# A change to a kernel

A Trainium2 kernel in raw Bass. Each change is traced through the code before it is run; then its result is given, and at the end why.

## The inputs

From the reference program:

~~~python
D_MODEL = 1024
BATCH = 1
SEQ = 512
DEPTH = 2
HEAD_DIM = 64
ROPE_THETA = 10000.0
NORM_EPS = 1e-6
Q_BLOCK = 128
NEG_INF = -1e30
FORCE_SELECT = 1e9
NSA_HEADS = 8
NSA_KV_GROUPS = 2
NSA_HEADS_PER_GROUP = NSA_HEADS // NSA_KV_GROUPS
NSA_CMP_LEN = 32
NSA_CMP_STRIDE = 16
NSA_SEL_LEN = 64
NSA_SEL_TOPK = 16
NSA_WINDOW = 512
NSA_BRANCHES = 3
MOBA_HEADS = 8
MOBA_BLOCK = 256
MOBA_TOPK = 3
MEM_LEN = 256
MEM_HEADS = 4
RET_HEADS = 4
RET_QK_DIM = D_MODEL // RET_HEADS
RET_V_DIM = 2 * D_MODEL // RET_HEADS
RET_CHUNK = 128
NSA_Q_W = NSA_HEADS * HEAD_DIM
NSA_KV_W = NSA_KV_GROUPS * HEAD_DIM
MOBA_W = MOBA_HEADS * HEAD_DIM
MEM_W = MEM_HEADS * HEAD_DIM
RET_QK_W = RET_HEADS * RET_QK_DIM
RET_V_W = RET_HEADS * RET_V_DIM
EVEN_SPLITS = (NSA_Q_W, NSA_KV_W, NSA_KV_W, NSA_KV_W, NSA_KV_W, NSA_KV_W, NSA_KV_W,
               NSA_BRANCHES * NSA_HEADS, NSA_Q_W,
               MOBA_W, MOBA_W, MOBA_W, MOBA_W,
               MEM_W, MEM_W)
DEPTH_2 = 1
ATT_HEADS = 8
def setup_inputs(seed=0):
    out = dict(first_inputs(seed))
    for name, value in second_inputs(seed + 1).items():
        if name != "x":
            out[name + "_2"] = value
    return out
def setup_inputs(seed=0):
    import zlib
    import numpy as np
    out = dict(_drawn_inputs(seed))
    spreads = {}
    factors = {'l0_norm_g': 6.254,
     'l0_nsa_gate_b': 6.514,
     'l0_cmp_pe_k': 8.0,
     'l0_cmp_pe_v': 9.9,
     'mem_norm_g': 8.0,
     'attn_sink_2': 64.0,
     'norm_ple_2': 2.945,
     'l1_norm_g': 8.0}
    for name, (base, spread) in spreads.items():
        noise = np.random.default_rng([zlib.crc32(name.encode()), seed]).standard_normal(out[name].shape)
        drawn = base * np.exp(spread * noise) if base else spread * noise
        out[name] = jnp.asarray(drawn.astype(out[name].dtype))
    for name, factor in factors.items():
        out[name] = (out[name] * factor).astype(out[name].dtype)
    return out
~~~

## The kernel

This version passes the check below. Parts that the changes do not touch are left out, as marked.

~~~python
from contextlib import ExitStack
import numpy as np
import concourse.bass as bass
from concourse import mybir
F32 = mybir.dt.float32
I32 = mybir.dt.int32
ALU = mybir.AluOpType
ACT = mybir.ActivationFunctionType
AX = mybir.AxisListType
P = 128
T = 512
TT = T // P
D = 1024
KD = D // P
# ... lines 15 to 25 left out
CONST = {}
VEC = {}
# ... lines 28 to 89 left out
def build(nc, a, out):
    es = ExitStack()
    with es:
# ... lines 93 to 106 left out
        hT = sb("hT", [P, KD, T])
        pos = sb("pos", [P, 2, T], I32)
        tabs = sb("tabs", [P, 2, T])
        cos, sin = tabs[:, 0, :], tabs[:, 1, :]
        arena = nc.sbuf_base
        fence = sb("arena", [P, NT, T])
        def at(name, tile, shape, dt=F32, skip=0):
            uses[name] = uses.get(name, 0) + 1
            name = name if uses[name] == 1 else f"{name}_{uses[name]}"
            return nc.alloc_sbuf_tensor_at(name, shape, dt, offset=arena + 4 * T * tile + skip)
        ring.extend(at(f"ring{i}", 8 * (i - RING), [P, SLOT]) for i in range(RING, 5))
        ring.append(hT[:, :, :].rearrange("p k n -> p (k n)"))
        def tiles(name, where):
            return [at(f"{name}{i}", t, [P, T])[:, :] for i, t in enumerate(where)]
        def con(name, i=None, n=None):
            at_, width = CONST[name]
            if i is not None:
                at_, width = at_ + i * n, n
            return cst[:, at_:at_ + width]
        def par(name, i=None):
            at_, width = VEC[name]
            return vec[:, at_:at_ + width] if i is None else vec[:, at_ + i:at_ + i + 1]
        ident = con("ident")
        ones = con("ones")
        stored = sem("stored")
        w_loaded = [sem(f"w_loaded{i}") for i in range(WIDE)]
        tiles_done = sem("tiles_done")
        act_evac = sem("act_evac")
        dve_evac = sem("dve_evac")
        act_self = sem("act_self")
        dve_self = sem("dve_self")
        pool_self = sem("pool_self")
        pe_self = sem("pe_self")
        squared, raw_ready, summed = sem("squared"), sem("raw_ready"), sem("summed")
        var_ready, root_ready = sem("var_ready"), sem("root_ready")
        turns_ready, tables_done = sem("turns_ready"), sem("tables_done")
        counts = {"tiles": 0, "act": 0, "dve": 0, "squared": 0, "raw": 0, "norms": 0, "summed": 0, "tables": 0}
        class Own:
            def __init__(self, s):
                self.s, self.n = s, 0
            def __call__(self, ins):
                self.n += 1
                ins.then_inc(self.s, 1)
                return self.n
            def wait(self, eng, n=None):
                if (n or self.n) > 0:
                    eng.wait_ge(self.s, n or self.n)
        actq, dveq, poolq, peq = Own(act_self), Own(dve_self), Own(pool_self), Own(pe_self)
        stream = []
        last_tile = {}
        issued = [0]
        def add_block(w, rows, c0, n):
            kt = rows // P
            assert kt * n <= SLOT
            stream.append((w[:, c0:c0 + n].rearrange("(k p) n -> p k n", p=P), kt, n))
            return len(stream) - 1
        def slot(j):
            e = j - EXP[0][0]
            if e < 0:
                return j % RING
            return (2, 3, 4, EXP[0][0] % RING, (EXP[0][0] + 1) % RING, 5)[e % WIDE]
        def block_ap(j):
            _, kt, n = stream[j]
            return ring[slot(j)][:, 0:kt * n].rearrange("p (k n) -> p k n", k=kt)
        EVEN = {}
        w = a["l0_w_in"]
        for name, c0, n in [("kv1", 512, 512), ("kv2", 1024, 280), ("nq", 0, 512), ("nz", 1304, 512),
                            ("mq", 1816, 512), ("mk", 2328, 512), ("mv", 2840, 512), ("mz", 3352, 512),
                            ("e", 3864, 512)]:
            EVEN[name] = add_block(w, D, c0, n)
        MK0 = add_block(a["l0_w_mem_kv"], D, 0, 512)
        MK1 = add_block(a["l1_w_mem_kv"], D, 0, 512)
        w = a["l0_w_out"]
        WO0 = []
        for c in range(4):
            WO0.append(len(stream))
            stream.append((w[:, c * 256:(c + 1) * 256], 10, 256))
        ODD = [add_block(a["l1_w_in"], D, c * 512, 512) for c in range(13)]
# ... lines 185 to 195 stand in the diff
        WO2 = [add_block(a["w_out_2"][0], D, c * 512, 512) for c in range(2)]
        EXP = []
        for p in range(NE // 2):
            blocks = []
            for w in ("w_exp_gate_2", "w_exp_up_2", "w_exp_down_2"):
                for half in range(2):
                    for e in range(2):
                        blocks.append(add_block(a[w][0, 2 * p + e, half * 512:(half + 1) * 512, :], 512, 0, D))
            EXP.append(blocks)
        WPL = add_block(a["w_ple_2"][0], 256, 0, 1024)
        WPG = [add_block(a["w_ple_gate_2"][0], D, c * 512, 512) for c in range(2)]
        def load_special(sp, j):
# ... lines 208 to 213 stand in the diff
                        sp.dma_start(dst[:, k, :].rearrange("p (i g d) -> p g i d", g=2, i=4)[:, g],
                                     view[:, k, :].rearrange("p (g i d) -> p g i d", g=2, i=4)[:, g]).then_inc(s, 16)
                return
            pairs = view[0:512, :].rearrange("(g i d) n -> g d i n", g=2, i=4)
            for g in range(2):
                sp.dma_start(dst[g * 64:(g + 1) * 64, 0:4, :], pairs[g]).then_inc(s, 16)
# ... lines 220 to 226 stand in the diff
            level[slot(j)] += 16 * (1 if j not in special else 3 if j in WO0 else 16 if j in paired else 2)
            loads_of[j] = level[slot(j)]
        def issue_blocks(sp, upto):
            while issued[0] < min(upto, len(stream)):
                j = issued[0]
                e = j - EXP[0][0]
                last = j - RING if e < 0 else j - WIDE if e >= WIDE else j - 5 if e in (3, 4) else -1
                if last >= 0:
                    sp.wait_ge(tiles_done, last_tile[last])
                if j in special:
                    load_special(sp, j)
                else:
                    sp.dma_start(block_ap(j), stream[j][0]).then_inc(w_loaded[slot(j)], 16)
                issued[0] += 1
        def wait_block(pe, j):
            pe.wait_ge(w_loaded[slot(j)], loads_of[j])
        class Jobs:
            def __init__(self, jobs, banks):
                self.jobs, self.banks, self.t0 = jobs, banks, counts["tiles"]
                self.order = sorted(range(len(jobs)), key=lambda n: (jobs[n].get("late", n), "late" in jobs[n], n))
                self.done_at, self.waited, self.mine = {}, set(), None
                for n in self.order:
                    counts[jobs[n]["eng"]] += 1
                    self.done_at[n] = (act_evac if jobs[n]["eng"] == "act" else dve_evac, counts[jobs[n]["eng"]])
                counts["tiles"] += len(jobs)
                for n, job in enumerate(jobs):
                    if job.get("block") is not None:
                        last_tile[job["block"]] = self.t0 + n + 1
                self.used = [j["block"] for j in jobs if j.get("block") is not None]
            def issue(self, sp, upto=None):
                if self.used and max(self.used) < EXP[0][0]:
                    issue_blocks(sp, upto or min(max(self.used) + RING + 1, EXP[0][0]))
            def out(self, n):
                return self.jobs[n]["out"](bank[self.banks[n % len(self.banks)]])
            def product(self, pe, n, lo=0, hi=99):
                job, nb = self.jobs[n], len(self.banks)
                if lo == 0:
                    if job.get("block") is not None and job["block"] not in self.waited:
                        self.waited.add(job["block"])
                        wait_block(pe, job["block"])
                    if n >= nb:
                        pe.wait_ge(*self.done_at[n - nb])
                    if job.get("after") is not None:
                        pe.wait_ge(*self.done_at[job["after"]])
                    for need in job.get("needs", ()):
                        pe.wait_ge(*need)
                if "columns" in job:
                    mm = job["columns"](pe, self.out(n))
                    hi = lo
                else:
                    mats = job["mats"]
                    hi = min(hi, len(mats))
                    for i in range(lo, hi):
                        if "ready" in job:
                            pe.wait_ge(*job["ready"][i])
                        if "mats_after" in job:
                            pe.wait_ge(*self.done_at[job["mats_after"][i]])
                        mm = pe.matmul(self.out(n), *mats[i], start=i == 0, stop=i == len(mats) - 1)
                    if hi < len(mats):
                        return
                mm.then_inc(tiles_done, 1)
            def take(self, eng, kind, n):
                job = self.jobs[n]
                if job["eng"] == kind:
                    if self.mine is not None and kind == "dve":
                        eng.wait_ge(*self.mine)
                    if kind == "dve":
                        self.mine = self.done_at[n]
                    eng.wait_ge(tiles_done, self.t0 + n + 1)
                    for m in job.get("with", ()):
                        eng.wait_ge(*self.done_at[m])
                    job["evac"](eng, self.out(n), actq if kind == "act" else dveq).then_inc(self.done_at[n][0], 1)
                if kind + "_then" in job:
                    job[kind + "_then"](eng, self.done_at[n])
        def run_products(jobs, begin=None, upto=None, end_sync=None):
            dense = Jobs(jobs, range(6))
            begin = begin or {}
            with nc.Block() as block:
                @block.sync
                def _(sp):
                    if "sync" in begin:
                        begin["sync"](sp)
                    dense.issue(sp, upto)
                    if end_sync is not None:
                        end_sync(sp)
                @block.tensor
                def _(pe):
                    for n in range(len(jobs)):
                        dense.product(pe, n)
                @block.scalar
                def _(act):
                    if "act" in begin:
                        begin["act"](act)
                    for n in dense.order:
                        dense.take(act, "act", n)
                @block.vector
                def _(dve):
                    if "dve" in begin:
                        begin["dve"](dve)
                    for n in dense.order:
                        dense.take(dve, "dve", n)
        def whole(b):
            return b[:, :]
        def to(dst, func=None, scale=1.0):
            def evac(eng, ps, own):
                if own is actq:
                    return eng.activation(dst, ps, func or ACT.Copy, scale=scale)
                if not isinstance(scale, float) or scale != 1.0:
                    return eng.tensor_scalar(dst, ps, scale, None, ALU.mult)
                return eng.tensor_copy(dst, ps)
            return evac
        def times(dst, factor, scale=None):
            def evac(dve, ps, own):
                if scale is None:
                    return dve.tensor_tensor(dst, ps, factor, ALU.mult)
                return dve.scalar_tensor_tensor(dst, ps, scale, factor, ALU.mult, ALU.mult)
            return evac
        def then_act(dst, func):
            def hook(act, done):
                act.wait_ge(*done)
                act.activation(dst, dst, func)
            return hook
        def fm_mats(j, c, src, n=P, kt=KD):
            wb = block_ap(j)
            return [(wb[:, k, c:c + n], src[:, k, :]) for k in range(kt)]
# ... lines 352 to 354 left out
        class Factor:
# ... lines 356 to 363 left out
            def columns_job(self, diag, needs):
# ... lines 365 to 394 left out
                return dict(columns=columns, out=lambda b: b[:, 0:len(self.accs) * nt], eng="dve", evac=evac, act_then=root,
                            needs=needs)
            def row_job(self, diag, i, after, more=None):
# ... lines 398 to 404 left out
                return dict(mats=[(ones, diag[i])], out=lambda b: b[:, 0:n], eng="dve", evac=evac, after=after)
        def squares_of(x, gains, h, gain, sq, accs):
# ... lines 407 to 437 left out
            return dict(act=on_act, add=add, act_then=act_then, dve_then=dve_then,
                        ready=[(raw_ready, r0 + k + 1) for k in range(KD)],
                        summed=(summed, counts["summed"]))
        def turns_of(position, inv, ang, u, kk):
# ... lines 442 to 446 left out
            def on_dve(dve):
# ... lines 448 to 452 left out
                for i, (dst, turn) in enumerate(((cos, 0.25), (sin, 0.0))):
# ... lines 454 to 462 left out
                    dve.tensor_scalar(dst, u, -3.1415925, None, ALU.max).then_inc(turns_ready, 1)
            def on_act(act):
                for i, dst in enumerate((cos, sin)):
                    act.wait_ge(turns_ready, 2 * n - 1 + i)
                    act.activation(dst, dst, ACT.Sin).then_inc(tables_done, 1)
            return dict(dve=on_dve, act=on_act, done=(tables_done, 2 * n))
# ... lines 469 to 577 left out
        NQ, NKC, NVC, NKS, NKW, NZ, MQ, MK, MZ, EQ, EZ = 0, 4, 5, 6, 7, 8, 12, 16, 20, 24, 26
# ... lines 579 to 594 left out
        raw = squares_of(xT, [lambda m: 1.0], hT, lambda m: par("g_l0", m), [xsq], xfac.accs)
# ... lines 596 to 600 left out
        def load_x(sp):
            for c in range(4):
                sp.dma_start(xT[:, 2 * c:2 * c + 2, :], a["xT"][2 * c * P:(2 * c + 2) * P, :]
# ... lines 604 to 635 left out
        jobs = []
        def fm(j, c, tile, scale=1.0):
            jobs.append(dict(block=j, mats=fm_mats(j, c, hT), out=whole, eng="act", evac=to(proj[:, tile, :], None, scale)))
            return len(jobs) - 1
        def fm_row(j, c, tile, func=None, scale=None):
            dst = proj[:, tile, :]
            jobs.append(dict(block=j, mats=fm_mats(j, c, hT), out=whole, eng="dve", evac=times(dst, row, scale)))
            if func is not None:
                jobs[-1]["act_then"] = then_act(dst, func)
        def rotary(tile, src):
# ... lines 646 to 651 left out
            jobs.append(dict(block=None, mats=[(con("rot"), x)], out=whole, eng="dve", evac=evac, after=src))
        def tm(j, c, n, dst, t):
            jobs.append(dict(block=j, mats=tm_mats(j, c, n, hT, t), out=lambda b: b[:, 0:n], eng="act",
                             evac=to(dst, None, xfac.col(t)), **{"with": [cols]}))
# ... lines 656 to 670 left out
        jobs.append(xfac.row_job(xdiag, 0, cols, more=(cos, sin)))
# ... lines 672 to 681 left out
        for t in range(TT):
            jobs.append(dict(block=j, mats=tm_mats(j, 256, 24, hT, t), out=lambda b: b[:, 0:24], eng="dve",
# ... lines 684 to 687 left out
        for i in range(4):
            dst = proj[:, NZ + i, :]
            jobs.append(dict(block=EVEN["nz"], mats=fm_mats(EVEN["nz"], i * P, hT), out=whole, eng="dve",
                             evac=times(dst, row), act_then=then_act(dst, ACT.Silu)))
# ... lines 692 to 714 left out
        for l, j in enumerate((MK0, MK1)):
            for i in range(2):
                jobs.append(dict(block=j, mats=[(block_ap(j)[:, k, i * P:(i + 1) * P], memh[:, k, :]) for k in range(KD)],
                                 out=lambda b: b[:, 0:MEM], eng="dve", evac=times(memk[l][:, i, :], mfac.rows[0])))
            for t in range(2):
                jobs.append(dict(block=j, mats=[(memh[:, k, t * P:(t + 1) * P], block_ap(j)[:, k, 256:512])
# ... lines 721 to 723 left out
        run_products(jobs, begin=dict(sync=load_x, act=begin_act, dve=begin_dve))
# ... lines 725 to 856 left out
        def set_evac(dst, n):
            def evac(dve, ps, r):
                return dve.tensor_tensor(dst, ps[:, 0:n * HD].rearrange("p (h d) -> p h d", d=HD),
# ... lines 860 to 862 left out
        for branch, kt_, v in ((1, NKS, nvs), (2, NKW, nvw)):
            for t in range(TT):
                groups.append(dict(units=units_of(t, [head(NQ + h % 4, h // 4) for h in range(8)],
# ... lines 866 to 869 left out
        for t in range(TT):
            groups.append(dict(units=units_of(t, [head(MQ + h // 2, h % 2) for h in range(8)],
# ... lines 872 to 875 left out
        for t in range(TT):
            groups.append(dict(units=[(head(EQ + h // 2, h % 2)[:, t * P:(t + 1) * P],
# ... lines 878 to 920 left out
        raw = squares_of(xT, [lambda m: 1.0], hT, lambda m: par("g_l1", m), [tiles("l1_sq", range(54, 62))], fac1.accs)
# ... lines 922 to 926 left out
        jobs = []
        for c, j in enumerate(WO0):
            for m in (2 * c, 2 * c + 1):
                jobs.append(dict(block=j, mats=[(block_ap(j)[:, k, (m % 2) * P:(m % 2 + 1) * P], y0[k]) for k in range(10)],
                                 out=whole, eng="dve", evac=add_to(m), act_then=raw["act_then"](m),
                                 dve_then=raw["dve_then"](m)))
        def fm1(j, c, evac, eng, **more):
            jobs.append(dict(block=j, mats=fm_mats(j, c, hT), out=whole, eng=eng, evac=evac, **more))
# ... lines 935 to 957 left out
        for c in range(4):
            for t in range(TT):
                j = ODD[4 + c]
                jobs.append(dict(block=j, mats=tm_mats(j, 0, 512, hT, t), out=whole, eng="act",
                                 evac=to(rv[:, t, c * 512:(c + 1) * 512], None, fac1.col(t)), **{"with": [cols1]}))
        row1 = fac1.rows[0]
        for i in range(16):
            fm1(ODD[8 + i // 4], (i % 4) * P, times(rz[i], row1), "dve", act_then=then_act(rz[i], ACT.Silu))
        for i in range(2):
            fm1(ODD[12], i * P, times(eq[i], row1, 0.125), "dve")
        for i in range(2):
            fm1(ODD[12], 256 + i * P, times(ez[i], row1), "dve", act_then=then_act(ez[i], ACT.Silu))
        run_products(jobs, begin=dict(act=turns["act"], dve=turns["dve"]))
        memo = at("mem_out1", 32, [P, TT, 4, HD])
        groups = [dict(units=[(eq[h // 2][(h % 2) * 64:(h % 2) * 64 + 64, t * P:(t + 1) * P],
# ... lines 973 to 997 left out
        sT = hT[:, 0:4, :]
        ro = hT[:, 4:8, :]
# ... lines 1000 to 1062 left out
                    dve.wait_ge(act_self, a1 + 9)
                    dveq(dve.reciprocal(st, st))
                last_steps(RH - 1)
            @block.scalar
            def _(act):
                for h in range(RH):
                    d1, p1 = first_of[h], p0 + 13 * h
                    if h + 1 < RH:
                        act.wait_ge(dve_self, d1 + TT)
                        act.dma_start(decay[:, :], a["decay"][:, (h + 1) * T:(h + 2) * T])\
                           .then_inc(decay_loaded, 16)
                    for m in range(4):
                        if h > 0:
                            act.wait_ge(dve_self, d1 + TT + 4 + m + 1)
                        act.wait_ge(pe_self, p1 + 4 + m + 1)
                        actq(act.activation(ro[:, m, :], bank[4 + m][:, :], ACT.Copy))
                    for m in range(4):
                        act.wait_ge(dve_self, mean_of[h] + 1 + m)
                        if m >= 2:
                            act.wait_ge(pe_self, p1 + 10 + m - 2)
                        actq(act.activation(rq2[:, m % 2, :], ro[:, m, :], ACT.Square))
                    act.wait_ge(dve_self, mean_of[h] + 5)
                    actq(act.activation(st, st, ACT.Sqrt))
        y1 = rz + ez
        aq = at("aq", 0, [P, 4, T])
        AQ = [aq[:, i, :] for i in range(4)]
        AK, = tiles("ak", (4,))
        av = at("av", 5, [P, TT, P])
        z = at("z", 6, [16, 2, T])
        GQ, GK = tiles("gq", range(12, 16)), tiles("gk", range(16, 20))
        gv = [at(f"gv{t}", w, [P, D]) for t, w in enumerate((8, 10, 20, 22))]
        GR = tiles("gr", range(46, 54))
        GA = tiles("ga", range(38, 46))
        GG = tiles("gg", [24, 25, 26, 27, 54, 55, 56, 57])
        tmp = at("rot_tmp2", 58, [P, 2, T])
        fac2 = Factor("l2", tiles("l2_acc", (33, 34)), tiles("l2_row", (37, 32)))
        diag2 = tiles("l2_diag", (35, 36))
        r1_row, r2_row = fac2.rows
        raw = squares_of(xT, [lambda m: 1.0, lambda m: par("g_fin", m)], hT, lambda m: gfm[:, m:m + 1],
                         [tiles("l2_sq", range(12, 20)), tiles("l2_sqg", range(46, 54))], fac2.accs)
        turns = turns_of(pos[:, 1, :], con("inv2"), *tiles("turn_l2", range(3)))
        res = xT
        def restore(m):
            def hook(dve, done):
                dve.wait_ge(*raw["ready"][m])
                dveq(dve.scalar_tensor_tensor(res[:, m, :], res[:, m, :], par("g_fin", m), r1_row, ALU.mult, ALU.mult))
            return hook
        jobs = []
        for m, j in enumerate(WO1):
            jobs.append(dict(block=j, mats=[(block_ap(j)[:, k, :], y1[k]) for k in range(18)], out=whole, eng="dve",
                             evac=add_to(m), act_then=raw["act_then"](m), dve_then=raw["dve_then"](m)))
        def fm2(name, c, evac, eng, func=None, dst=None):
            j = W2[name]
            jobs.append(dict(block=j, mats=fm_mats(j, c, hT), out=whole, eng=eng, evac=evac))
            if func is not None:
                jobs[-1]["act_then"] = then_act(dst, func)
            return len(jobs) - 1
        def rotary2(x, src):
            def evac(dve, ps, own):
                own(dve.tensor_tensor(tmp[:, 0, :], ps, sin, ALU.mult))
                own(dve.tensor_tensor(tmp[:, 1, :], x, cos, ALU.mult))
                own.wait(dve)
                return dve.tensor_tensor(x, tmp[:, 0, :], tmp[:, 1, :], ALU.add)
            jobs.append(dict(block=None, mats=[(con("rot2"), x)], out=whole, eng="dve", evac=evac, after=src))
        def query2(i):
            jobs.append(dict(block=W2["aq"], mats=fm_mats(W2["aq"], i * P, hT), out=whole, eng="act",
                             evac=to(AQ[i], None, 0.125)))
            return len(jobs) - 1
        c = [query2(0)]
        jobs[-1]["ready"] = raw["ready"]
        cols2 = len(jobs)
        jobs.append(fac2.columns_job(diag2, [raw["summed"]]))
        jobs[cols2]["dve_then"] = lambda dve, done: dve.wait_ge(tables_done, 6)
        c.append(query2(1))
        jobs.append(fac2.row_job(diag2, 1, cols2, more=(cos, sin)))
        jobs.append(fac2.row_job(diag2, 0, cols2))
        c += [query2(2), query2(3)]
        c.append(fm2("akv", 0, to(AK), "act"))
        for t in range(TT):
            jobs.append(dict(block=W2["akv"], mats=tm_mats(W2["akv"], 128, 128, hT, t), out=lambda b: b[:, 0:128], eng="act",
                             evac=to(av[:, t, :], None, fac2.col(t, 1)), **{"with": [cols2]}))
        for i in range(4):
            rotary2(AQ[i], c[i])
        rotary2(AK, c[4])
        run_products(jobs, begin=dict(act=turns["act"], dve=turns["dve"]))
        up = at("gla_up", 30, [16, 2, 512])
# ... lines 1149 to 1156 stand in the diff
        for i in range(4):
            fm2("gk", i * P, times(GK[i], r2_row), "dve")
        for i in range(8):
            jobs[-8 + i]["dve_then"] = restore(i)
        for c in range(2):
            for t in range(TT):
                j = W2[f"gv{c}"]
                jobs.append(dict(block=j, mats=tm_mats(j, 0, 512, hT, t), out=whole, eng="act",
                                 evac=to(gv[t][:, c * 512:(c + 1) * 512], None, fac2.col(t, 1))))
        dense = Jobs(jobs, (0, 1))
        units = [(t, i) for t in range(TT) for i in range(4)]
        NU = len(units)
        assert NU + 2 == len(jobs)
        band_p = [at(f"band_p{i}", 58, [P, 2, 384], skip=3072 * i) for i in range(2)]
        band_pt = [at(f"band_pt{i}", 33, [P, 2, 384], skip=3072 * i) for i in range(2)]
        nsink = sb("nsink", [P, 8])
        bst = sb("band_stats", [P, 2, 4, 2])
        b_score, b_peak, b_exp, b_scaled = sem("b_score"), sem("b_peak"), sem("b_exp"), sem("b_scaled")
        b_turn, b_turned, b_value, b_out = sem("b_turn"), sem("b_turned"), sem("b_value"), sem("b_out")
        def reach(t):
            return max(t - 1, 0), min(t + 2, TT)
        def of_pair(x, i):
            return x.rearrange("p (g i) -> p i g", g=2)[:, i]
        with nc.Block() as block:
            @block.sync
            def _(sp):
                for i, name in enumerate(("fwd", "bwd")):
                    sp.dma_start(up[:, i, :], a[f"gla_gate_up_{name}_2"][0]).then_inc(up_loaded, 16)
                dense.issue(sp)
            @block.tensor
            def _(pe):
                for s in range(NU + 2):
                    dense.product(pe, s)
                    if s < NU:
                        t, i = units[s]
                        lo, hi = reach(t)
                        if s > 0:
                            pe.wait_ge(b_exp, s)
                        for g in range(2):
                            r = slice(g * 64, (g + 1) * 64)
                            mm = pe.matmul(psum[:, 2 + g, 0:(hi - lo) * P], AQ[i][r, t * P:(t + 1) * P],
                                           AK[r, lo * P:hi * P], start=True, stop=True)
                        mm.then_inc(b_score, 1)
                    if 1 <= s <= NU:
                        n = s - 1
                        lo, hi = reach(units[n][0])
                        pe.wait_ge(b_scaled, n + 1)
                        if n > 0:
                            pe.wait_ge(b_turned, n)
                        for g in range(2):
                            for b in range(hi - lo):
                                mm = pe.transpose(psum[:, 4 + g, b * P:(b + 1) * P], band_p[n % 2][:, g, b * P:(b + 1) * P],
                                                  ident)
                        mm.then_inc(b_turn, 1)
                    if s >= 2:
                        n = s - 2
                        t, i = units[n]
                        lo, hi = reach(t)
                        pe.wait_ge(b_turned, n + 1)
                        if i == 0 and t >= 2:
                            pe.wait_ge(b_out, t - 1)
                        for b in range(hi - lo):
                            for g in range(2):
                                mm = pe.matmul(bank[6 + t % 2][g * 64:(g + 1) * 64, i * P:(i + 1) * P],
                                               av[:, lo + b, g * 64:(g + 1) * 64], band_pt[n % 2][:, g, b * P:(b + 1) * P],
                                               start=b == 0, stop=b == hi - lo - 1)
                        mm.then_inc(b_value, 1)
            @block.vector
            def _(dve):
                dveq(dve.tensor_scalar(nsink[:, :], par("sink"), -1.0, None, ALU.mult))
                for s in range(NU + 2):
                    dense.take(dve, "dve", s)
                    if s >= NU:
                        continue
                    t, i = units[s]
                    lo, hi = reach(t)
                    w = (hi - lo) * P
                    nm, tot, es, rv_ = (bst[:, s % 2, x, :] for x in range(4))
                    dve.wait_ge(b_score, s + 1)
                    if t > 0:
                        dveq(dve.tensor_tensor(psum[:, 2:4, 0:P], psum[:, 2:4, 0:P],
                                               con("behind").unsqueeze(1).to_broadcast([P, 2, P]), ALU.add))
                    if t < TT - 1:
                        dveq(dve.tensor_tensor(psum[:, 2:4, w - P:w], psum[:, 2:4, w - P:w],
                                               con("causal").unsqueeze(1).to_broadcast([P, 2, P]), ALU.add))
                    dveq.wait(dve)
                    dveq(dve.tensor_reduce(nm, psum[:, 2:4, 0:w], AX.X, ALU.max, negate=True))
                    dveq.wait(dve)
                    dve.tensor_tensor(nm, nm, of_pair(nsink, i), ALU.min).then_inc(b_peak, 1)
                    dve.wait_ge(b_exp, s + 1)
                    dveq(dve.tensor_tensor(tot, tot, es, ALU.add))
                    dveq.wait(dve)
                    dveq(dve.reciprocal(rv_, tot))
                    dveq.wait(dve)
                    p = band_p[s % 2][:, :, 0:w]
                    dve.tensor_tensor(p, p, rv_.unsqueeze(2).to_broadcast([P, 2, w]), ALU.mult).then_inc(b_scaled, 1)
            @block.scalar
            def _(act):
                for s in range(NU + 2):
                    dense.take(act, "act", s)
                    if 1 <= s <= NU:
                        n = s - 1
                        lo, hi = reach(units[n][0])
                        w = (hi - lo) * P
                        act.wait_ge(b_turn, n + 1)
                        if n >= 2:
                            act.wait_ge(b_value, n - 1)
                        act.activation(band_pt[n % 2][:, :, 0:w], psum[:, 4:6, 0:w], ACT.Copy).then_inc(b_turned, 1)
                    if s < NU:
                        t, i = units[s]
                        lo, hi = reach(t)
                        w = (hi - lo) * P
                        nm, tot, es = (bst[:, s % 2, x, :] for x in range(3))
                        act.wait_ge(b_peak, s + 1)
                        if s >= 2:
                            act.wait_ge(b_turn, s - 1)
                        for g in range(2):
                            act.activation(band_p[s % 2][:, g, 0:w], psum[:, 2 + g, 0:w], ACT.Exp, bias=nm[:, g:g + 1],
                                           accum_out=tot[:, g:g + 1])
                        for g in range(2):
                            ins = act.activation(es[:, g:g + 1], par("sink", 4 * g + i), ACT.Exp, bias=nm[:, g:g + 1])
                        ins.then_inc(b_exp, 1)
                    if s >= 2 and units[s - 2][1] == 3:
                        t = units[s - 2][0]
                        act.wait_ge(b_value, s - 1)
                        act.activation(aq[:, :, t * P:(t + 1) * P], bank[6 + t % 2].rearrange("p (i q) -> p i q", i=4),
                                       ACT.Copy).then_inc(b_out, 1)
        jobs = []
        for i in range(8):
            fm2(f"gr{i // 4}", (i % 4) * P, times(GR[i], r2_row), "dve")
        for i in range(8):
            fm2(f"ga{i // 4}", (i % 4) * P, times(GA[i], r2_row), "dve")
        for i in range(8):
            fm2(f"gg{i // 4}", (i % 4) * P, times(GG[i], r2_row), "dve")
        dense = Jobs(jobs, (0, 1))
        la, t1, t2, cum = tiles("gla_scan", range(33, 37))
        sets = [tiles("gla_set", (28, 29, 37)), [pos[:, 0, :].bitcast(F32), pos[:, 1, :].bitcast(F32), *tiles("gla_ke", (62,))]]
        decs = [sb(f"gla_dec{i}", [P, 8]) for i in range(2)]
        am = at("gla_am", 5, [P, TT, P])
        ket = at("gla_ket", 4, [P, TT, P])
        st_ = at("gla_state", 58, [P, 8, 256])
        hsq = [tabs[:, v, :] for v in range(2)]
        X, A, K, O = bank[2], bank[3], bank[4:6], bank[6:8]
        turns = [(h, d) for h in range(4) for d in range(2)]
        NT_ = len(turns)
        zs, z_abs, z_min, lns, sums, decayed, mixed = (sem("zs"), sem("z_abs"), sem("z_min"), sem("lns"), sem("sums"),
                                                       sem("decayed"), sem("mixed"))
        attn_done, am_done, ket_t, ket_out, kv_done, chain = (sem("attn_done"), sem("am_done"), sem("ket_t"),
                                                              sem("ket_out"), sem("kv_done"), sem("chain"))
        inter_done, o_copied, hn_sum, hn_root, hn_out, silued = (sem("inter_done"), sem("o_copied"), sem("hn_sum"),
                                                                 sem("hn_root"), sem("hn_out"), sem("silued"))
        hn_ln, sigmoided = sem("hn_ln"), sem("sigmoided")
        cum3 = cum.rearrange("p (c l) -> p c l", l=64)
        g3 = cum3[:, :, 63:64].to_broadcast([P, 8, 64])
        def c3(x):
            return x.rearrange("p (c l) -> p c l", l=64)
        def bias(n):
            h, d = turns[n]
            return par("bias_f" if d == 0 else "bias_b", h)
        def chunks(n):
            return list(range(8)) if turns[n][1] == 0 else list(range(7, -1, -1))
        def kv_at(i):
            return K[i % 2][:, i // 2 % 2 * 256:i // 2 % 2 * 256 + 256]
        with nc.Block() as block:
            @block.sync
            def _(sp):
                dense.issue(sp)
            @block.tensor
            def _(pe):
                def half(x):
                    if x < 2 * len(jobs):
                        dense.product(pe, x // 2, x % 2 * 4, x % 2 * 4 + 4)
                def gate(n):
                    h, d = turns[n]
                    if n >= 2:
                        pe.wait_ge(ket_out, n - 1)
                    elif n == 1:
                        pe.wait_ge(z_min, 1)
                    pe.matmul(X[:, :], up[:, d, h * P:(h + 1) * P], z[:, d, :], start=True, stop=True).then_inc(zs, 1)
                def head_sums(h):
                    pe.wait_ge(o_copied, 2 * h + 2)
# ... lines 1338 to 1410 left out
            def _(act):
# ... lines 1412 to 1441 left out
                for n, (h, d) in enumerate(turns):
# ... lines 1443 to 1452 left out
                    if n == 3:
                        for i in range(8):
                            act.wait_ge(*dense.done_at[i])
# ... lines 1456 to 1459 left out
            def _(dve):
# ... lines 1461 to 1513 left out
                dense.take(dve, "dve", 0)
                for n, (h, d) in enumerate(turns):
# ... lines 1516 to 1522 left out
                    dense.take(dve, "dve", j)
# ... lines 1524 to 1529 left out
                    dense.take(dve, "dve", j + 1)
# ... lines 1531 to 1534 left out
                    if j + 2 < len(jobs):
                        dense.take(dve, "dve", j + 2)
# ... lines 1537 to 1543 left out
        raw = squares_of(res, [lambda m: 1.0], hT, lambda m: par("g_ffn", m),
                         [tiles("ffn_sq", [28, 29, 30, 31, 56, 57, 58, 59])], ffn.accs)
        router_loaded, ple_loaded = sem("router_loaded"), sem("ple_loaded")
        jobs = []
# ... lines 1548 to 1560 left out
        for m in range(8):
            jobs.append(dict(block=WBA, mats=[(block_ap(WBA)[:, k, m * P:(m + 1) * P], AQ[k]) for k in range(4)],
                             out=whole, eng="dve", evac=times_gate(GA[m], m + 1)))
        for m in range(8):
            j = WBG[m // 4]
            jobs.append(dict(block=j, mats=[(block_ap(j)[:, k, (m % 4) * P:(m % 4 + 1) * P], GR[k]) for k in range(8)],
                             out=whole, eng="dve", evac=times_gate(GG[m], 9 + m, GA[m])))
        for m in range(8):
            j = WO2[m // 4]
            jobs.append(dict(block=j, mats=[(block_ap(j)[:, k, (m % 4) * P:(m % 4 + 1) * P], GA[k]) for k in range(8)],
# ... lines 1571 to 1578 left out
        run_products(jobs, begin=dict(act=small_loads), upto=EXP[0][0] + 3)
# ... lines 1580 to 1617 left out
        with nc.Block() as block:
            @block.sync
            def _(sp):
                issue_blocks(sp, EXP[0][5])
                sp.wait_ge(rows_t, 8)
                issue_blocks(sp, EXP[-1][-1] + WIDE + 1)
            @block.tensor
            def _(pe):
# ... lines 1626 to 1647 left out
                for t in range(TT):
                    for k in range(KD):
                        mm = pe.matmul(bank[0][:, t * NE:(t + 1) * NE], hT[:, k, t * P:(t + 1) * P], wr[:, k, :],
                                       start=k == 0, stop=k == KD - 1)
                mm.then_inc(logit_t, 1)
                for n in range(8):
                    if n >= 4:
                        pe.wait_ge(rows_out, n - 3)
                    for k in range(4):
                        mm = pe.transpose(bank[1 + n % 4][:, k * P:(k + 1) * P],
                                          hT[:, 4 * (n % 2) + k, (n // 2) * P:(n // 2 + 1) * P], ident)
# ... lines 1659 to 1849 left out
        raw = squares_of(res, [lambda m: 1.0], hT, lambda m: par("g_ple", m), [tiles("ple_sq", [32, 33, 34, 35, 36, 37, 48, 49])],
# ... lines 1851 to 1856 left out
        jobs = []
        for m in range(8):
            jobs.append(dict(mats=[(ye[NL % 4][:, m * P:(m + 1) * P], put[NL % 4])], out=whole, eng="dve", evac=add_res(m),
                             act_then=raw["act_then"](m), dve_then=raw["dve_then"](m)))
        for m in range(8):
            jobs.append(dict(block=WPL, mats=[(block_ap(WPL)[:, k, m * P:(m + 1) * P], pT_[:, k, :]) for k in range(2)],
# ... lines 1863 to 1872 left out
        def gate_then(m):
# ... lines 1874 to 1890 left out
            return dict(act_then=on_act, dve_then=on_dve)
        for m in range(8):
            j = WPG[m // 4]
            jobs.append(dict(block=j, mats=fm_mats(j, (m % 4) * P, hT), out=whole, eng="dve",
                             evac=times(gate[m], pfac.rows[0]), **gate_then(m)))
# ... lines 1896 to 1914 left out
        jobs.append(dict(mats=[(ones, ldiag[0])], out=whole, eng="dve", evac=last_evac, after=lcols))
        end_at = (dve_evac, counts["dve"] + sum(j["eng"] == "dve" for j in jobs))
        def store(sp):
            for m in range(KD):
                sp.wait_ge(*((scaled, m + 1) if m < KD - 1 else end_at))
                sp.dma_start(out.rearrange("(k p) n -> p k n", p=P)[:, m, :], last[:, m, :]).then_inc(stored, 16)
            sp.wait_ge(stored, 16 * KD)
        run_products(jobs, end_sync=store)
# ... lines 1923 to 1961 left out
~~~

## The check

Each version is built for the chip and then run in the instruction-level simulator with its race detector on. The run must end, and the outputs must be finite and agree with the reference within bounds. A version can fail by a data race, a semaphore race, a deadlock, NaN or inf, wrong values, a read of memory that it has not written, or a refusal by the build. The simulator fills memory that was never written with NaN and refuses most reads of bytes that still belong to an earlier tile. The race detector takes semaphore waits and drains, with what follows from them, as order. Queue order serves between TensorE's matmuls and transposes, except in the row-tile case below; on another engine it does not order a compute instruction's write after an earlier compute instruction's read, whatever the distance. It also counts as data races, when nothing orders them, two engines on one PSUM bank and 32-partition quadrant, reads included; two matmuls from different row tiles of one tiling mode into one bank and quadrant; and two Pool instructions in which different Q7 cores both read or both write the same 16 partitions, the cores being counted from each operand's start partition. A wait on an engine's compute instruction covers its earlier compute instructions. Most reads of SBUF or PSUM bytes last written under another tensor's name are refused, padding included.

## Change 1, to the kernel above

~~~diff
--- before.py
+++ after.py
@@ -185,11 +185,12 @@
         WO1 = [add_block(a["l1_w_out"], 18 * P, c * 128, 128) for c in range(8)]
         W2 = {}
         w = a["w_in_2"][0]
-        for name, c0, n in [("aq", 0, 512), ("akv", 512, 256), ("z", 3840, 32), ("gq", 768, 512), ("gk", 1280, 512),
+        for name, c0, n in [("aq", 0, 512), ("akv", 512, 256), ("gq", 768, 512), ("gk", 1280, 512),
                             ("gv0", 1792, 512), ("gv1", 2304, 512), ("gr0", 2816, 512), ("gr1", 3328, 512),
                             ("ga0", 3872, 512), ("ga1", 4384, 512), ("gg0", 4896, 512),
                             ("gg1", 5408, 512)]:
             W2[name] = add_block(w, D, c0, n)
+        stream[W2["akv"]] = (w, KD, 288)
         WBA = len(stream)
         stream.append((a["w_branch_attn_2"][0], 4, 1024))
         WBG = [add_block(a["w_branch_gla_2"][0], D, c * 512, 512) for c in range(2)]
@@ -208,6 +209,11 @@
             dst = block_ap(j)
             view, kt, n = stream[j]
             s = w_loaded[slot(j)]
+            if j == W2["akv"]:
+                for c0, c1, at_ in ((512, 768, 0), (3840, 3872, 256)):
+                    sp.dma_start(dst[:, :, at_:at_ + c1 - c0],
+                                 view[:, c0:c1].rearrange("(k p) n -> p k n", p=P)).then_inc(s, 16)
+                return
             if j in paired:
                 for g in range(2):
                     for k in range(kt):
@@ -220,7 +226,7 @@
             if kt > 4:
                 sp.dma_start(dst[:, 4:kt, :], view[512:kt * P, :].rearrange("(k p) n -> p k n", p=P)).then_inc(s, 16)
         paired = {EVEN["nq"], EVEN["nz"], W2["aq"]}
-        special = set(WO0) | {WBA} | paired
+        special = set(WO0) | {WBA, W2["akv"]} | paired
         loads_of = {}
         level = [0] * WIDE
         for j in range(len(stream)):
@@ -1149,8 +1155,8 @@
         up_loaded = sem("up_loaded")
         jobs = []
         for i in range(2):
-            j = W2["z"]
-            jobs.append(dict(block=j, mats=fm_mats(j, 16 * i, hT, 16), out=lambda b: b[0:16, :], eng="dve",
+            j = W2["akv"]
+            jobs.append(dict(block=j, mats=fm_mats(j, 256 + 16 * i, hT, 16), out=lambda b: b[0:16, :], eng="dve",
                              evac=times(z[:, i, :], r2_row[0:16, :])))
         for i in range(4):
             fm2("gq", i * P, times(GQ[i], r2_row, float(P) ** -0.5), "dve")
~~~

### Trace

1. The diff, hunk by hunk.
 - Hunk 1 removes the block "z" from `W2`, so every later stream index drops by one. It also replaces the "akv" entry by `(w, KD, 288)`, 288 columns per k.
 - Hunk 2 gives `load_special` a branch for `W2["akv"]`: two DMAs into `dst[:, :, 0:256]` and `dst[:, :, 256:288]`, each adding 16 to `w_loaded[slot(j)]`.
 - Hunk 3 puts `W2["akv"]` in `special`, which alters `level` and `loads_of`.
 - Hunk 4 makes the two z jobs of the GLA run read block `W2["akv"]` at columns 256 and 272. The outputs stay `b[0:16, :]` and `z[:, i, :]`.

2. Is the new stream entry well formed? `w` is still `a["w_in_2"][0]` at that line, since the rebinding in the `EXP` loop comes later. `block_ap` takes `kt * n` = 8*288 = 2304 elements of the slot, where 8*512 = 4096 elements are already in use for other blocks. It fits.

3. Do the two loads cover the block? The pairs are (512, 768, 0) and (3840, 3872, 256). The destination widths are 256 and 32, the source widths are the same, and `view[:, c0:c1].rearrange("(k p) n -> p k n", p=P)` gives [128, 8, width]. Columns 0:128 serve `AK`, 128:256 serve `av`, and 256:288 serve the two z halves. All 288 columns are written, and each source column matches the old "akv" and "z" blocks.

4. Does the semaphore count agree? `level[slot(j)] += 16 * (1 if j not in special else 3 if j in WO0 else 16 if j in paired else 2)`. For "akv" the last arm gives 2, so +32, and the branch issues two DMAs of 16. `wait_block` waits for the full sum, as the Trainium skill requires before data may be taken as landed. Nothing is amiss in the count.

5. The ring depth is in lines left out, but it can be read from printed ones. `slot` for the expert blocks lists `(2, 3, 4, EXP[0][0] % RING, (EXP[0][0] + 1) % RING, 5)`, six different slots, and `ring{i}` runs over `range(RING, 5)`; with `e in (3, 4)` waiting on `j - 5`, e = 3 takes the slot of EXP[0][0] - 2. So RING is 2 and WIDE is 6. The one-place index shift moves the parity of `EXP[0][0]`, and the slot formula follows it. No fault comes from the shift itself.

6. Now the lifetime of the "akv" slot. Let WO1[7] = b. Then aq = b+1, akv = b+2, gq = b+3, gk = b+4, gv0 = b+5. Slots alternate, so akv and gk share a slot, and aq and gq share the other.

7. The projection run that computes `AQ`, `AK` and `av` has these jobs: 0 to 7 are WO1; 8 is query 0; 9 columns; 10 query 1; 11 and 12 rows; 13 and 14 queries; 15 `AK`; 16 to 19 `av`; 20 to 24 rotary. The `Jobs` constructor sets `last_tile[job["block"]] = self.t0 + n + 1`, so after it `last_tile[akv]` = t0+20.

8. What does the sync engine issue in that run? `dense.issue(sp, upto)` has no `upto`, so `issue_blocks(sp, upto or min(max(self.used) + RING + 1, EXP[0][0]))` with `max(self.used)` = b+2 gives b+5. The loop `while issued[0] < min(upto, len(stream))` therefore reaches j = b+4, which is gk.

9. For j = b+4, `last = j - RING` = b+2 = akv, and `sp.wait_ge(tiles_done, last_tile[last])` uses the value held at that moment: t0+20. The z jobs do not exist yet in Python, since their `Jobs` is built after this `run_products` call. So once the last `av` matmul is done, gk's load of 4096 elements per partition begins to overwrite the slot holding the z columns.

10. Can the later `Jobs` repair this? It sets `last_tile[akv]` to its own t0+2, but `issued[0]` is already b+5, so gk is never issued again and the new value guards nothing. The second run begins issuing at gv0, whose `last` is gq.

11. The reader: in the second run, s = 0 calls `dense.product(pe, 0)`, job z half 0, block akv. `self.waited` is empty, so `wait_block(pe, akv)` waits `w_loaded[slot]` for `loads_of[akv]`, a level reached before the `AK` matmul. Then eight matmuls read `block_ap(akv)[:, k, 256:272]`, free offsets k*288+256 up to 7*288+272 = 2288. All of these lie inside the 4096 elements that gk's DMA writes.

12. Could something order that DMA against the matmul? The only wait on gk's completion printed is `wait_block` for gk, first met at job 6 (`fm2("gk", 0, ...)`), after the z jobs on the tensor queue. The sync body only starts the load; a DMA's landing is known from its completion semaphore, per the Trainium skill, and PE has not waited for that level. The first five waits of `dense.product` in this run concern akv and gq. What the end of `nc.Block()` does with outstanding DMAs is not printed; an engine meeting would not by itself cover a load that finishes later.

13. Would a landed gk be harmless? No: the columns would hold gk weights in a 512-wide layout read with a 288 stride, giving wrong gate logits. So even if the order were fixed, values would go wrong.

14. Remaining places. `assert NU + 2 == len(jobs)`: 2+4+4+8 = 18 = 16+2, unchanged. `z` writes and `r2_row[0:16, :]` are as before. No wait forms a cycle: gk waits only for tiles of an earlier run. The operand shapes of the z matmul, [128, 16] by [128, 512] into `b[0:16, :]`, are unchanged. The slot view stays under the same ring tensor, so no stale-name refusal arises.

15. Weighing. The one fault is the early reuse of akv's slot: gk's DMA write and the z matmuls' reads of the same ring bytes have no order between them on any schedule. The race detector is expected to report this before any output is compared; wrong values would be the next consequence. The forecast is a data race on the ring slot shared by "akv" and "gk".

Verdict before the run: it fails with a data race (chance of passing: 3 in 100).

### Result

The version failed with a data race.

~~~text
RaceCondition: Single-core race (core 0)
READ(ring1) without proper synchronization with prior op WRITE(ring1) that updates w_loaded1 to 640, but this READ only waited on w_loaded1 >= 624. The prior op is SDMA packets on HWDGE queue of SP (qSPDynamicHW) engines 0,1,2,3,4,5,6,7,8,9,10,11,12,13,14,15 (#97 on engine 0).
Prior Instruction I-6008 :  SP DMACopy wait:S[tiles_done]>=153 out=[dt.float32@ring1_set:[[4096, 128], [512, 8], [1, 512]]] in=[dt.float32@in_w_in_2_set+1280:[[5920, 128], [757760, 8], [1, 512]]] queue=qSPDynamicHW mode=Copy oob_is_err=True cce_op=AluOpType.bypass single_packet=False ant_dge_precooked=True  update:S[w_loaded1]+=16
Current Instruction I-6523 :  PE Matmult wait:S[w_loaded1]>=624 out=[dt.float32@bank_set:[[4096, 16], [1, 512]]] in=[dt.float32@hT_set:[[4096, 128], [1, 512]], dt.float32@ring1_set+256:[[4096, 128], [1, 16]]] start_tensor_calc=True stop_tensor_calc=False tile_size=(128, 32) tile_position=(0, 0) 
~~~

## Trying a fix

Steps 8 to 11 found it: I-6008 is gk's load into `ring1`, issued in the projection run at `tiles_done` >= 153, the t0+20 of step 9; I-6523 is the first z matmul, waiting only for 624 while that load adds up to 640. gk must stay unissued until the z jobs are registered.

~~~diff
--- before.py
+++ after.py
@@ -1151,5 +1151,5 @@
             rotary2(AQ[i], c[i])
         rotary2(AK, c[4])
-        run_products(jobs, begin=dict(act=turns["act"], dve=turns["dve"]))
+        run_products(jobs, begin=dict(act=turns["act"], dve=turns["dve"]), upto=W2["gk"])
         up = at("gla_up", 30, [16, 2, 512])
         up_loaded = sem("up_loaded")
~~~

The projection run now stops after gq. The next `Jobs` sets `last_tile` of akv to its second z job before gk is issued, so gk's write and its increments follow both z matmuls and their wait. Those jobs need only akv and gq, both already issued, so no cycle arises, and no count or space changes. The remaining risk is a second fault hidden behind the first, for instance in left-out lines that depend on the shifted indices. Chance of passing: 94 in 100.

The patched version passed the check.

The run confirms that, with issue stopped before gk, the z matmuls no longer race with its load; the patched version was not run on a chip. This cures the fault: the guard now includes both z jobs. Those two jobs take only akv from the ring; gq, named beside it above, is first read by job 2. The merged block stays. Given up is the early issue of gk beside the projection run; before the change, gk was also issued only in the next run. The same `Jobs` rule shows no other printed place to mend.

## Why change 1 failed

The deciding rule is the code's: a slot's guard counts only tiles already planned when the load is issued. Before the change z was its own block, and gk, which reused its slot, was issued in the run whose `Jobs` had registered the z tiles.

A chip could be harmed: by the Trainium skill's DMA page only the full completion count shows landed data, and a landed gk replaces the z columns (not run).

The trace in hindsight. The forecast before the run was right, by the real cause. Steps 7 to 9 decided it.

Step 12 has one false phrase: "The first five waits of `dense.product` in this run concern akv and gq". Only two waits concern those blocks. From job 2 on, `pe.wait_ge(*self.done_at[n - nb])` adds an evacuation wait per job, so six waits precede job 6. None is for gk, so the finding stands.

Step 12 left open what the end of `nc.Block()` does with outstanding DMAs. The message shows that it did not order this one. Step 13's wrong values were not reached by a run. Its last sentence, "So even if the order were fixed, values would go wrong", holds only for an order that lands gk before the z matmuls. The patch puts gk after them, and that version passed. The patched version passed with the guard alone corrected, which fits the trace's finding that the layout and the load counts were sound.

To carry over. When a weight block is merged into one that an earlier run loads, find the last reader of the shared slot and check that the slot's reuse guard is computed after that reader is counted; a guard fixed while the earlier run is built cannot cover jobs built later.
